# Hybrid layer: gated linear attention, multiscale pooling, squared-ReLU MLP, RMS norms

A Trainium2 kernel in Tile, and a series of changes to it. Each change is traced through the code, then its result is given.

One pass handles 16 meta tokens and 256 sequence tokens: the input projections, chunked gated linear attention, windowed pooling, the output projection and an eight-group MLP. The weights in `wts` arrive in 2048-column chunks, and `split` divides each into F32R high and low parts on ScalarE and VectorE; TensorE then accumulates three products per tile in PSUM. The small pieces of work, such as norms, gates, states, outputs and transposes, wait as closures in the list `side`, and `run_side` issues them in list order between groups of projection matmuls. Tile orders readers and writers from this code order, and each pool tag owns a fixed number of slots that its tiles take in first-write order. Tag `m` serves inputs, states and split activations in turn, tag `tmp` the short-lived attention and pooling tiles.

## The reference

~~~python
import jax, jax.numpy as jnp
from jax import lax
import numpy as np
D_MODEL = 2048
BATCH = 1
SEQ = 256
DEPTH = 1
N_META = 16
CHUNK = 64
MIX_WIDTH = D_MODEL
GLA_WIDTH = MIX_WIDTH // 2
POOL_WIDTH = MIX_WIDTH - GLA_WIDTH
GLA_HEADS = 4
GLA_DV = GLA_WIDTH // GLA_HEADS
GLA_DK = GLA_DV // 2
GLA_KW = GLA_HEADS * GLA_DK
GATE_RANK = 16
GATE_TAU = 16.0
POOL_WINDOWS = (2, 4, 8, 16)
POOL_GROUPS = len(POOL_WINDOWS)
POOL_GC = POOL_WIDTH // POOL_GROUPS
D_FF = 4 * D_MODEL
EPS = 1e-6
SPLIT_POINTS = (
    GLA_KW,
    2 * GLA_KW,
    2 * GLA_KW + GLA_WIDTH,
    2 * GLA_KW + 2 * GLA_WIDTH,
    2 * GLA_KW + 2 * GLA_WIDTH + GATE_RANK,
)
D_IN = 2 * GLA_KW + 2 * GLA_WIDTH + GATE_RANK + POOL_WIDTH
kernel_name = "hybrid_gla_multiscale_pool_meta"
def rmsnorm(x, w):
    xf = x.astype(jnp.float32)
    y = xf * lax.rsqrt(jnp.mean(xf * xf, axis=-1, keepdims=True) + EPS)
    return (y * w.astype(jnp.float32)).astype(x.dtype)
def gla_chunked(q, k, v, logg):
    B, T, H, DK = q.shape
    DV = v.shape[-1]
    N = T // CHUNK
    def chunks(a):
        return a.reshape(B, N, CHUNK, H, a.shape[-1]).transpose(0, 3, 1, 2, 4)
    q, k, v, logg = chunks(q), chunks(k), chunks(v), chunks(logg)
    G = jnp.cumsum(logg, axis=3)
    G_last = G[:, :, :, -1:, :]
    q_dec = q * jnp.exp(G)
    k_inv = k * jnp.exp(-G)
    causal = jnp.tril(jnp.ones((CHUNK, CHUNK), dtype=bool))
    scores = jnp.einsum('bhncd,bhnsd->bhncs', q_dec, k_inv)
    scores = jnp.where(causal, scores, 0.0)
    o_intra = jnp.einsum('bhncs,bhnsv->bhncv', scores, v)
    k_to_end = k * jnp.exp(G_last - G)
    dS = jnp.einsum('bhncd,bhncv->bhndv', k_to_end, v)
    decay = jnp.exp(G_last[:, :, :, 0, :])
    def step(S, inp):
        dec, ds = inp
        return dec[..., None] * S + ds, S
    S0 = jnp.zeros((B, H, DK, DV), jnp.float32)
    _, S_prev = lax.scan(step, S0, (decay.transpose(2, 0, 1, 3), dS.transpose(2, 0, 1, 3, 4)))
    S_prev = S_prev.transpose(1, 2, 0, 3, 4)
    o_inter = jnp.einsum('bhncd,bhndv->bhncv', q_dec, S_prev)
    o = o_intra + o_inter
    return o.transpose(0, 2, 3, 1, 4).reshape(B, T, H, DV)
def multiscale_pool(pu, pool_w, pool_scale):
    B, L, _ = pu.shape
    xg = pu.astype(jnp.float32).reshape(B, L, POOL_GROUPS, POOL_GC)
    cs = jnp.pad(jnp.cumsum(xg, axis=1), ((0, 0), (1, 0), (0, 0), (0, 0)))
    t = jnp.arange(L)
    win = jnp.array(POOL_WINDOWS, dtype=jnp.int32)
    lo = jnp.maximum(t[:, None] + 1 - win[None, :], 0)
    g_idx = jnp.arange(POOL_GROUPS)[None, :]
    window_sum = cs[:, 1:] - cs[:, lo, g_idx]
    count = (t[:, None] + 1 - lo).astype(jnp.float32)[None, :, :, None]
    y = window_sum / count - xg
    y = jnp.einsum('blgc,gcd->blgd', y, pool_w.astype(jnp.float32))
    return y.reshape(B, L, POOL_WIDTH) * pool_scale.astype(jnp.float32)
def hybrid_layer(h, norm1_w, w_in, gate_w2, gate_b, gla_norm_w, pool_w, pool_scale,
                 w_out, norm2_w, mlp_w1, mlp_w2):
    B, L, _ = h.shape
    u = rmsnorm(h, norm1_w)
    proj = u @ w_in
    q, k, v, r, glr, pu = jnp.split(proj, SPLIT_POINTS, axis=-1)
    g_raw = (glr @ gate_w2 + gate_b).astype(jnp.float32)
    logg = jax.nn.log_sigmoid(g_raw) / GATE_TAU
    pad = (-N_META) % CHUNK
    def heads(a, d):
        a = a.astype(jnp.float32).reshape(B, L, GLA_HEADS, d)
        return jnp.pad(a, ((0, 0), (pad, 0), (0, 0), (0, 0)))
    o = gla_chunked(heads(q, GLA_DK) * (GLA_DK ** -0.5), heads(k, GLA_DK),
                    heads(v, GLA_DV), heads(logg, GLA_DK))[:, pad:]
    o = rmsnorm(o, gla_norm_w)
    gate_out = jax.nn.silu(r.astype(jnp.float32)).reshape(B, L, GLA_HEADS, GLA_DV)
    o_gla = (o * gate_out).reshape(B, L, GLA_WIDTH)
    o_pool = multiscale_pool(pu, pool_w, pool_scale)
    mixed = jnp.concatenate([o_gla, o_pool], axis=-1).astype(h.dtype)
    h = h + mixed @ w_out
    z = rmsnorm(h, norm2_w) @ mlp_w1
    h = h + jnp.square(jax.nn.relu(z)) @ mlp_w2
    return h
def setup_inputs(seed: int = 0) -> dict:
    key = jax.random.key(seed)
    ks = jax.random.split(key, 16)
    f32 = jnp.float32
    nrm = lambda k, shape, s: jax.random.normal(k, shape, f32) * s
    return {
        "x": nrm(ks[0], (BATCH, SEQ, D_MODEL), 1.0),
        "meta_tokens": nrm(ks[1], (N_META, D_MODEL), 1.0),
        "norm1_w": 1.0 + nrm(ks[2], (DEPTH, D_MODEL), 0.02),
        "w_in": nrm(ks[3], (DEPTH, D_MODEL, D_IN), D_MODEL ** -0.5),
        "gate_w2": nrm(ks[4], (DEPTH, GATE_RANK, GLA_KW), GATE_RANK ** -0.5),
        "gate_b": nrm(ks[5], (DEPTH, GLA_KW), 0.1),
        "gla_norm_w": 1.0 + nrm(ks[6], (DEPTH, GLA_DV), 0.02),
        "pool_w": nrm(ks[7], (DEPTH, POOL_GROUPS, POOL_GC, POOL_GC), POOL_GC ** -0.5),
        "pool_scale": 1.0 + nrm(ks[8], (DEPTH, POOL_WIDTH), 0.1),
        "w_out": nrm(ks[9], (DEPTH, MIX_WIDTH, D_MODEL), MIX_WIDTH ** -0.5),
        "norm2_w": 1.0 + nrm(ks[10], (DEPTH, D_MODEL), 0.02),
        "mlp_w1": nrm(ks[11], (DEPTH, D_MODEL, D_FF), D_MODEL ** -0.5),
        "mlp_w2": nrm(ks[12], (DEPTH, D_FF, D_MODEL), D_FF ** -0.5),
        "final_norm_w": 1.0 + nrm(ks[13], (D_MODEL,), 0.02),
    }
def reference(x, meta_tokens, norm1_w, w_in, gate_w2, gate_b, gla_norm_w, pool_w,
              pool_scale, w_out, norm2_w, mlp_w1, mlp_w2, final_norm_w):
    B = x.shape[0]
    meta = jnp.broadcast_to(meta_tokens[None].astype(x.dtype), (B, N_META, D_MODEL))
    h = jnp.concatenate([meta, x], axis=1)
    for i in range(DEPTH):
        h = hybrid_layer(h, norm1_w[i], w_in[i], gate_w2[i], gate_b[i], gla_norm_w[i],
                         pool_w[i], pool_scale[i], w_out[i], norm2_w[i], mlp_w1[i], mlp_w2[i])
    h = rmsnorm(h, final_norm_w)
    return h[:, N_META:]
_drawn_inputs = setup_inputs
def setup_inputs(seed=0):
    import zlib
    import numpy as np
    out = dict(_drawn_inputs(seed))
    spreads = {}
    factors = {'norm1_w': 3.012,
     'gate_b': 3.486,
     'gla_norm_w': 20.308,
     'norm2_w': 10.806,
     'final_norm_w': 21.343,
     'pool_scale': 3.202}
    for name, (base, spread) in spreads.items():
        noise = np.random.default_rng([zlib.crc32(name.encode()), seed]).standard_normal(out[name].shape)
        drawn = base * np.exp(spread * noise) if base else spread * noise
        out[name] = __import__('jax').numpy.asarray(drawn.astype(out[name].dtype))
    for name, factor in factors.items():
        out[name] = (out[name] * factor).astype(out[name].dtype)
    return out
~~~

## The kernel

This version passes the check below.

~~~python
from contextlib import ExitStack
import concourse.bass as bass
import concourse.tile as tile
from concourse import mybir
from concourse._compat import with_exitstack
F32 = mybir.dt.float32
F32R = mybir.dt.float32r
I32 = mybir.dt.int32
AF = mybir.ActivationFunctionType
ALU = mybir.AluOpType
PSUM = bass.MemoryType.PSUM
P = 128
D = 2048
KD = D // P
S = 256
NT = S // P
META = 16
L = META + S
H = 4
DK = 128
DV = 256
RANK = 16
FF = 4 * D
GROUPS = 8
EPS = 1e-6
MAGIC = 0x5F3759DF
C_ID, C_TRI, C_AFT, C_ONE, C_MASK, C_MAFT = 0, 128, 256, 384, 512, 640
N_CONST = 656
@with_exitstack
def hybrid_gla_pool_kernel(
    ctx: ExitStack,
    tc: tile.TileContext,
    wts: bass.AP,
    xT: bass.AP,
    x: bass.AP,
    meta: bass.AP,
    w_glr: bass.AP,
    gate_w2: bass.AP,
    rows: bass.AP,
    cols: bass.AP,
    pool_w: bass.AP,
    const: bass.AP,
    out: bass.AP,
):
    nc = tc.nc
    act, dve, pe = nc.scalar, nc.vector, nc.tensor
    cp = ctx.enter_context(tc.tile_pool(name="cp", bufs=1))
    big = ctx.enter_context(tc.tile_pool(name="big", bufs=1))
    mp = ctx.enter_context(tc.tile_pool(name="mp", bufs=4))
    rawp = ctx.enter_context(tc.tile_pool(name="rawp", bufs=3))
    hip = ctx.enter_context(tc.tile_pool(name="hip", bufs=4))
    lop = ctx.enter_context(tc.tile_pool(name="lop", bufs=4))
    accp = ctx.enter_context(tc.tile_pool(name="accp", bufs=4, space=PSUM))
    gpp = ctx.enter_context(tc.tile_pool(name="gpp", bufs=4, space=PSUM))
    gstack = ctx.enter_context(ExitStack())
    gq = gstack.enter_context(tc.tile_pool(name="gq", bufs=1))
    gt = gstack.enter_context(tc.tile_pool(name="gt", bufs=4))
    def acc():
        return accp.tile([P, 512], F32, tag="acc", name="acc")
    def gp():
        return gpp.tile([P, 512], F32, tag="gp", name="gp")
    def split(raw, hi, lo):
        act.copy(out=hi, in_=raw)
        dve.tensor_tensor(out=lo, in0=raw, in1=hi.bitcast(F32), op=ALU.subtract)
    side = []
    def run_side(n=1):
        for _ in range(min(n, len(side))):
            side.pop(0)()
    def raw_chunk(ci, parts=1):
        raw = rawp.tile([P, 2048], F32, tag="raw", name="raw")
        n = 2048 // parts
        for i in range(parts):
            nc.sync.dma_start(out=raw[:, i * n : (i + 1) * n], in_=wts[ci, :, i * n : (i + 1) * n])
        return raw
    def halves(raw):
        res = []
        for hf in range(2):
            hi = hip.tile([P, 1024], F32R, tag="hi", name="hi")
            lo = lop.tile([P, 1024], F32R, tag="lo", name="lo")
            split(raw[:, hf * 1024 : (hf + 1) * 1024], hi, lo)
            res.append((hi, lo))
        return res
    cst = cp.tile([P, N_CONST], F32, name="cst")
    ident = cst[:, C_ID : C_ID + P]
    col = cp.tile([P, 24], F32, name="col")
    n2, psc = col[:, 0:16], col[:, 16:24]
    one = cp.tile([P, 1], F32, name="one")
    dve.memset(one, 1.0)
    warm = cp.tile([P, 1], F32, name="warm")
    act.activation(warm, one, AF.Exp)
    u_hi = big.tile([P, KD, L], F32R, tag="u_hi", name="u_hi")
    u_lo = big.tile([P, KD, L], F32R, tag="u_lo", name="u_lo")
    def load_x(k0, n):
        st = mp.tile([P, 4, L + 1], F32, tag="m", name="xTs")
        nc.sync.dma_start(out=st[:, :n], in_=xT[:, k0 : k0 + n, :])
        return st
    def make_u(k, st):
        w = st[:, L : L + 1]
        act.activation(u_hi[:, k, :], st[:, :L], AF.Copy, scale=w)
        dve.scalar_tensor_tensor(
            out=u_lo[:, k, :], in0=st[:, :L], scalar=w,
            in1=u_hi[:, k, :].bitcast(F32), op0=ALU.mult, op1=ALU.subtract,
        )
    glr_raw = gq.tile([P, KD * RANK], F32, name="glr_raw")
    g2 = gq.tile([48, 512], F32, name="g2")
    gb = gq.tile([P, 512], F32, name="gb")
    gnw = gq.tile([P, DV], F32, name="gnw")
    def rsqrt(dst, ssq, n, parts, w):
        v = cp.tile([P, w], F32, tag="rs_v", name="rs_v", bufs=2)[:parts]
        a = cp.tile([P, w], F32, tag="rs_a", name="rs_a", bufs=2)[:parts]
        dve.tensor_scalar(out=v, in0=ssq, scalar1=1.0 / n, scalar2=EPS, op0=ALU.mult, op1=ALU.add)
        dve.tensor_scalar(
            out=a.bitcast(I32), in0=v.bitcast(I32), scalar1=1, scalar2=None,
            op0=ALU.logical_shift_right,
        )
        dve.tensor_scalar(
            out=dst.bitcast(I32), in0=a.bitcast(I32), scalar1=-1, scalar2=MAGIC,
            op0=ALU.mult, op1=ALU.add,
        )
        for _ in range(3):
            dve.tensor_tensor(out=a, in0=v, in1=dst, op=ALU.mult)
            dve.scalar_tensor_tensor(out=a, in0=a, scalar=-0.5, in1=dst, op0=ALU.mult, op1=ALU.mult)
            dve.scalar_tensor_tensor(out=dst, in0=a, scalar=1.5, in1=dst, op0=ALU.add, op1=ALU.mult)
    ssq1 = cp.tile([P, 3], F32, name="ssq1")
    rstd = cp.tile([P, 3], F32, name="rstd")
    rbc = cp.tile([P, L], F32, name="rbc")
    def rms1():
        dve.memset(ssq1, 1.0)
        for t in range(3):
            n = P if t < 2 else META
            xn = mp.tile([P, D], F32, tag="m", name="xn")
            nc.sync.dma_start(out=xn[:n], in_=x[:, t, :] if t < 2 else meta)
            act.activation(xn[:n], xn[:n], AF.Square, accum_out=ssq1[:n, t : t + 1])
        rsqrt(rstd, ssq1, D, P, 3)
        ps = gp()
        for t in range(3):
            n = P if t < 2 else META
            o = META + t * P if t < 2 else 0
            dg = gt.tile([P, P], F32, tag="sm", name="dg")
            dve.tensor_scalar(
                out=dg[:n, :n], in0=ident[:n, :n], scalar1=rstd[:n, t : t + 1], scalar2=None, op0=ALU.mult
            )
            pe.matmul(ps[:, o : o + n], cst[:n, C_ONE : C_ONE + P], dg[:n, :n], start=True, stop=True)
        dve.tensor_copy(out=rbc, in_=ps[:, :L])
    def ws_strip(raws, lo_t, side=None):
        n = L - lo_t
        ps = [acc(), acc()]
        for c, raw in enumerate(raws):
            if callable(raw):
                raw = raw()
            for hf, (hi, lo) in enumerate(halves(raw)):
                for j in range(4):
                    k = c * 8 + hf * 4 + j
                    for m in range(2):
                        o = ps[m][:, :n]
                        cs = slice(j * 256 + m * P, j * 256 + (m + 1) * P)
                        pe.matmul(o, hi[:, cs], u_hi[:, k, lo_t:L], start=k == 0, stop=False)
                        pe.matmul(o, hi[:, cs], u_lo[:, k, lo_t:L], start=False, stop=False)
                        pe.matmul(o, lo[:, cs], u_hi[:, k, lo_t:L], start=False, stop=k == KD - 1)
                run_side()
        return [p[:, :n] for p in ps]
    def as_chunk(ps, ci, a_hi, a_lo, off, ks, k0, first, last):
        hs = halves(raw_chunk(ci))
        for j in range(4):
            hi, lo = hs[j // 2]
            cs = slice((j % 2) * 512, (j % 2 + 1) * 512)
            k = k0 + j
            for t in range(NT):
                ts = slice(off + t * P, off + (t + 1) * P)
                st, sp = first and j == 0, last and j == 3
                pe.matmul(ps[t], a_hi[:, k, ts], hi[:, cs], start=st, stop=False)
                pe.matmul(ps[t], a_hi[:, k, ts], lo[:, cs], start=False, stop=False)
                pe.matmul(ps[t], a_lo[:, k, ts], hi[:, cs], start=False, stop=sp)
            if j % 2:
                run_side()
    kp = [acc() for _ in range(H)]
    for c in range(4):
        raw = rawp.tile([P, 2048], F32, tag="raw", name="raw")
        xs = {}
        if c == 0:
            steps = ((0, 1), (1, 1), (2, 2))
        else:
            steps = ((0, 4),)
        for o, n in steps:
            st = load_x(4 * c + o, n)
            for j in range(n):
                xs[o + j] = st[:, j]
            nc.sync.dma_start(
                out=raw[:, o * 512 : (o + n) * 512], in_=wts[c, :, o * 512 : (o + n) * 512]
            )
        w = []
        for hf in range(2):
            hi = hip.tile([P, 1024], F32R, tag="hi", name="hi")
            lo = lop.tile([P, 1024], F32R, tag="lo", name="lo")
            for j in (2 * hf, 2 * hf + 1):
                make_u(4 * c + j, xs[j])
                cs = slice((j % 2) * 512, (j % 2 + 1) * 512)
                split(raw[:, j * 512 : (j + 1) * 512], hi[:, cs], lo[:, cs])
            w.append((hi, lo))
        for jj in ((0,), (1,), (2, 3)) if c == 0 else ((0, 1), (2, 3)) if c < 3 else ((0, 1, 2, 3),):
            for m in range(H):
                for j in jj:
                    k = 4 * c + j
                    hi, lo = w[j // 2]
                    o = kp[m][:, :L]
                    cs = slice((j % 2) * 512 + m * P, (j % 2) * 512 + (m + 1) * P)
                    pe.matmul(o, hi[:, cs], u_hi[:, k, :], start=k == 0, stop=False)
                    pe.matmul(o, hi[:, cs], u_lo[:, k, :], start=False, stop=False)
                    pe.matmul(o, lo[:, cs], u_hi[:, k, :], start=False, stop=k == KD - 1)
    ci = 4
    nc.sync.dma_start(out=glr_raw, in_=w_glr)
    nc.sync.dma_start(out=cst, in_=const)
    nc.sync.dma_start(out=col, in_=cols)
    nc.sync.dma_start(out=g2, in_=gate_w2)
    nc.sync.dma_start(out=gb, in_=rows[:, 0:512].partition_broadcast(P))
    nc.sync.dma_start(out=gnw, in_=rows[:, 512:768].partition_broadcast(P))
    kT = [gq.tile([P, L], F32, name=f"kT{h}") for h in range(H)]
    for m in range(H):
        if m % 2:
            dve.tensor_copy(out=kT[m], in_=kp[m][:, :L])
        else:
            act.copy(out=kT[m], in_=kp[m][:, :L])
    def norm_k():
        for m in range(H):
            dve.tensor_tensor(out=kT[m], in0=kT[m], in1=rbc, op=ALU.mult)
    side.append(rms1)
    side.append(norm_k)
    def ws_next(lo_t=0):
        nonlocal ci
        a, b = ci, ci + 1
        ci += 2
        return ws_strip([lambda: raw_chunk(a), lambda: raw_chunk(b)], lo_t)
    gl = gq.tile([P, KD, 48], F32R, name="gl")
    glr_v = glr_raw.rearrange("p (k c) -> p k c", c=RANK)
    dve.memset(gl.bitcast(F32), 0.0)
    act.copy(out=gl[:, :, 0:16], in_=glr_v)
    dve.tensor_tensor(
        out=gl[:, :, 32:48], in0=glr_v, in1=gl[:, :, 0:16].bitcast(F32), op=ALU.subtract
    )
    ps = acc()
    for k in range(KD):
        pe.matmul(ps[:48, :L], gl[:, k, :], u_hi[:, k, :], start=k == 0, stop=False)
        pe.matmul(ps[:48, :L], gl[:, k, :], u_lo[:, k, :], start=False, stop=k == KD - 1)
    glrT = gq.tile([48, L], F32, name="glrT")
    act.copy(out=glrT, in_=ps[:48, :L])
    lg = gq.tile([P, 3, 512], F32, name="lg")
    def log_gates():
        g = mp.tile([P, 3, 512], F32, tag="m", name="g")
        dve.memset(g[:, 2], 0.0)
        for t in (2, 0, 1):
            n = P if t < 2 else META
            o = META + t * P if t < 2 else 0
            ps = gp()
            pe.matmul(ps[:n], glrT[:, o : o + n], g2, start=True, stop=True)
            dve.scalar_tensor_tensor(
                out=g[:n, t], in0=ps[:n], scalar=rstd[:n, t : t + 1], in1=gb[:n], op0=ALU.mult, op1=ALU.add
            )
        act.activation(lg, g, AF.Abs)
        act.activation(lg, lg, AF.Exp, scale=-1.0)
        act.activation(lg, lg, AF.Ln, bias=1.0)
        dve.scalar_tensor_tensor(out=lg, in0=g, scalar=0.0, in1=lg, op0=ALU.min, op1=ALU.subtract)
    eG = [gq.tile([P, S], F32, name=f"eG{h}") for h in range(H)]
    ki = [gq.tile([P, S], F32, name=f"ki{h}") for h in range(H)]
    ke = [gq.tile([P, L], F32, name=f"ke{h}") for h in range(H)]
    ken = [gq.tile([P, 3 * DK], F32, name=f"ken{h}") for h in range(H)]
    def gates(h, t):
        hs = slice(h * DK, (h + 1) * DK)
        ps = gp()
        if t < 2:
            pe.matmul(ps[:, :256], lg[:, t, hs], cst[:, C_TRI : C_TRI + 256], start=True, stop=True)
            ts, us = slice(t * P, (t + 1) * P), slice(META + t * P, META + (t + 1) * P)
            act.activation(eG[h][:, ts], ps[:, 0:128], AF.Exp)
            act.activation(ki[h][:, ts], ps[:, 0:128], AF.Exp, scale=-1.0)
            act.activation(ke[h][:, us], ps[:, 128:256], AF.Exp)
        else:
            pe.matmul(
                ps[:, :META], lg[:META, 2, hs], cst[:META, C_MAFT : C_MAFT + META], start=True, stop=True
            )
            act.activation(ke[h][:, :META], ps[:, :META], AF.Exp)
            dve.tensor_tensor(out=ki[h], in0=kT[h][:, META:], in1=ki[h], op=ALU.mult)
            dve.tensor_tensor(out=ke[h], in0=kT[h], in1=ke[h], op=ALU.mult)
    def k_natural(h):
        ps = gp()
        for t in range(2):
            pe.transpose(ps[:, t * P : (t + 1) * P], ke[h][:, META + t * P : META + (t + 1) * P], ident)
        pe.transpose(ps[:META, 2 * P : 3 * P], ke[h][:, :META], ident)
        act.copy(out=ken[h][:, : 2 * P], in_=ps[:, : 2 * P])
        act.copy(out=ken[h][:META, 2 * P : 3 * P], in_=ps[:META, 2 * P : 3 * P])
    side.append(log_gates)
    for h in range(H):
        for t in range(3):
            side.append(lambda h=h, t=t: gates(h, t))
    for h in range(H):
        side.append(lambda h=h: k_natural(h))
    vn = [gq.tile([P if t < 2 else META, H * DV], F32, name=f"vn{t}") for t in range(3)]
    def values(i, p):
        vT = gt.tile([P, 544], F32, tag="tmp", name="vT")
        for m in range(2):
            dve.tensor_copy(out=vT[:, m * L : (m + 1) * L], in_=p[m])
        def back():
            for t in range(3):
                n = P if t < 2 else META
                o = META + t * P if t < 2 else 0
                ps = gp()
                for m in range(2):
                    pe.transpose(ps[:n, m * P : (m + 1) * P], vT[:, m * L + o : m * L + o + n], ident)
                act.activation(
                    vn[t][:, i * 256 : (i + 1) * 256], ps[:n, :256], AF.Copy, scale=rstd[:n, t : t + 1]
                )
        side.insert(0, back)
    for i in range(4):
        values(i, ws_next())
    qd = [gq.tile([P, S], F32, name=f"qd{h}") for h in range(H)]
    st_tiles = [mp.tile([P, 2, 4, DV], F32, tag="m", name=f"st{i}") for i in range(2)]
    st = [st_tiles[h // 2][:, h % 2] for h in range(H)]
    sc = [gq.tile([P, S], F32, name=f"sc{h}") for h in range(H)]
    gw = [gq.tile([P, H * DV], F32, name=f"gw{t}") for t in range(2)]
    ssqo = cp.tile([P, 2 * H], F32, name="ssqo")
    rso = cp.tile([P, 2 * H], F32, name="rso")
    def evac_q(h, p):
        dve.tensor_tensor(out=qd[h], in0=p, in1=rbc[:, META:], op=ALU.mult)
        dve.scalar_tensor_tensor(
            out=qd[h], in0=qd[h], scalar=float(DK) ** -0.5, in1=eG[h], op0=ALU.mult, op1=ALU.mult
        )
    def states(h):
        vs = slice(h * DV, (h + 1) * DV)
        ps = gp()
        pe.matmul(ps[:, :DV], ken[h][:META, 2 * P : 3 * P], vn[2][:, vs], start=True, stop=True)
        act.copy(out=st[h][:, 0], in_=ps[:, :DV])
        for c in range(3):
            t, r = c // 2, slice((c % 2) * 64, (c % 2) * 64 + 64)
            ps = gp()
            pe.matmul(ps[:, :DV], ken[h][r, t * P : (t + 1) * P], vn[t][r, vs], start=True, stop=True)
            dve.scalar_tensor_tensor(
                out=st[h][:, c + 1], in0=st[h][:, c], scalar=eG[h][:, c * 64 + 63 : c * 64 + 64],
                in1=ps[:, :DV], op0=ALU.mult, op1=ALU.add,
            )
    def scores(h):
        ps = gp()
        dve.memset(sc[h], 0.0)
        for t in range(2):
            ts = slice(t * P, (t + 1) * P)
            pe.matmul(ps[:, ts], ki[h][:, ts], qd[h][:, ts], start=True, stop=True)
        for t in range(2):
            ts = slice(t * P, (t + 1) * P)
            dve.copy_predicated(
                out=sc[h][:, ts], mask=cst[:, C_MASK : C_MASK + P].bitcast(I32), data=ps[:, ts]
            )
    def output(h, t):
        vs = slice(h * DV, (h + 1) * DV)
        ts = slice(t * P, (t + 1) * P)
        ps = gp()
        pe.matmul(ps[:, :DV], sc[h][:, ts], vn[t][:, vs], start=True, stop=False)
        for c in range(2):
            cs = slice(t * P + c * 64, t * P + c * 64 + 64)
            pe.matmul(
                ps[c * 64 : c * 64 + 64, :DV], qd[h][:, cs], st[h][:, 2 * t + c], start=False, stop=True
            )
        i = t * H + h
        junk = gt.tile([P, 544], F32, tag="tmp", name="junk")[:, :DV]
        act.activation(junk, ps[:, :DV], AF.Square, accum_out=ssqo[:, i : i + 1])
        dve.tensor_tensor(out=gw[t][:, vs], in0=ps[:, :DV], in1=gw[t][:, vs], op=ALU.mult)
    def evac_r(s, ps):
        for t in range(2):
            g = gw[t][:, s * 512 : (s + 1) * 512]
            act.activation(g, ps[t], AF.Silu, scale=rstd[:, t : t + 1])
            for h in range(2):
                dve.tensor_tensor(
                    out=g[:, h * DV : (h + 1) * DV], in0=g[:, h * DV : (h + 1) * DV], in1=gnw, op=ALU.mult
                )
    for i in range(2):
        p = ws_next(META)
        for m in range(2):
            evac_q(2 * i + m, p[m])
            side.append(lambda h=2 * i + m: states(h))
            side.append(lambda h=2 * i + m: scores(h))
    def evac_hl(hi, lo, ps):
        act.copy(out=hi, in_=ps)
        dve.tensor_tensor(out=lo, in0=ps, in1=hi.bitcast(F32), op=ALU.subtract)
    for s in range(2):
        rp = [acc(), acc()]
        for c in range(4):
            as_chunk(rp, ci, u_hi, u_lo, META, 4, 4 * c, c == 0, c == 3)
            ci += 1
        evac_r(s, rp)
        for h in (2 * s, 2 * s + 1):
            for t in range(2):
                side.append(lambda h=h, t=t: output(h, t))
    mg = []
    def gla_norm(t):
        rsqrt(rso[:, t * H : (t + 1) * H], ssqo[:, t * H : (t + 1) * H], DV, P, H)
        for h in range(H):
            vs = slice(h * DV, (h + 1) * DV)
            dve.tensor_scalar(
                out=gw[t][:, vs], in0=gw[t][:, vs], scalar1=rso[:, t * H + h : t * H + h + 1],
                scalar2=None, op0=ALU.mult,
            )
    def gla_T(t, b):
        if not mg:
            mg.append(mp.tile([P, 8, S], F32R, tag="m", name="mg_hi"))
            mg.append(mp.tile([P, 8, S], F32R, tag="m", name="mg_lo"))
        ps = gp()
        for j in range(4):
            k = b * 4 + j
            pe.transpose(ps[:, j * P : (j + 1) * P], gw[t][:, k * P : (k + 1) * P], ident)
        pv = ps.rearrange("p (j c) -> p j c", c=P)
        ts = slice(t * P, (t + 1) * P)
        evac_hl(mg[0][:, 4 * b : 4 * b + 4, ts], mg[1][:, 4 * b : 4 * b + 4, ts], pv)
    for t in range(2):
        side.append(lambda t=t: gla_norm(t))
    for t in range(2):
        for b in range(2):
            side.append(lambda t=t, b=b: gla_T(t, b))
    mo = []
    def pooling(g, p):
        pu = gt.tile([P, 2, L], F32, tag="tmp", name="pu")
        for m in range(2):
            dve.tensor_tensor(out=pu[:, m], in0=p[m], in1=rbc, op=ALU.mult)
        pw = gt.tile([P, 2, 256], F32, tag="pw", name="pw", bufs=2)
        nc.gpsimd.dma_start(out=pw, in_=pool_w[:, g])
        def rest():
            cur, lo = pu, 0
            for i in range(g + 1):
                w = 1 << i
                nxt = gt.tile([P, 2, L], F32, tag="tmp", name="win")
                lo += w
                dve.tensor_tensor(
                    out=nxt[:, :, lo:], in0=cur[:, :, lo:], in1=cur[:, :, lo - w : L - w], op=ALU.add
                )
                cur = nxt
            y = gt.tile([P, 2, L], F32, tag="tmp", name="y")
            dve.scalar_tensor_tensor(
                out=y[:, :, META:], in0=cur[:, :, META:], scalar=1.0 / (2 << g), in1=pu[:, :, META:],
                op0=ALU.mult, op1=ALU.subtract,
            )
            if not mo:
                mo.append(mp.tile([P, 8, S], F32R, tag="m", name="mo_hi"))
                mo.append(mp.tile([P, 8, S], F32R, tag="m", name="mo_lo"))
            for m in range(2):
                ps = gp()
                for k in range(2):
                    pe.matmul(
                        ps[:, :S], pw[:, k, m * P : (m + 1) * P], y[:, k, META:], start=k == 0, stop=k == 1
                    )
                c = 2 * g + m
                act.activation(mo[0][:, c], ps[:, :S], AF.Copy, scale=psc[:, c : c + 1])
                dve.scalar_tensor_tensor(
                    out=mo[1][:, c], in0=ps[:, :S], scalar=psc[:, c : c + 1],
                    in1=mo[0][:, c].bitcast(F32), op0=ALU.mult, op1=ALU.subtract,
                )
        return rest
    for g in range(4):
        p = ws_next()
        r = pooling(g, p)
        if g < 3:
            side.append(r)
        else:
            while side:
                side.pop(0)()
            r()
    gstack.close()
    lp = ctx.enter_context(tc.tile_pool(name="lp", bufs=1))
    zt = ctx.enter_context(tc.tile_pool(name="zt", bufs=3))
    h = lp.tile([P, NT, D], F32, name="h")
    for t in range(NT):
        nc.sync.dma_start(out=h[:, t, :], in_=x[:, t, :])
    fw = lp.tile([P, D], F32, name="fw")
    nc.gpsimd.dma_start(out=fw, in_=rows[:, 768 : 768 + D].partition_broadcast(P))
    ssq2 = cp.tile([P, NT, 4], F32, name="ssq2")
    rs2 = cp.tile([P, NT], F32, name="rs2")
    tot = cp.tile([P, NT], F32, name="tot")
    ssq3 = cp.tile([P, NT, 5], F32, name="ssq3")
    rs3 = cp.tile([P, NT], F32, name="rs3")
    u2_hi = big.tile([P, KD, S], F32R, tag="u_hi", name="u2_hi")
    u2_lo = big.tile([P, KD, S], F32R, tag="u_lo", name="u2_lo")
    def add_h(p, t, a, b, ssq=None):
        hs = h[:, t, a:b]
        dve.tensor_tensor(out=hs, in0=p, in1=hs, op=ALU.add)
        if ssq is not None:
            junk = zt.tile([P, 512], F32, tag="r", name="junk2")[:, : b - a]
            act.activation(junk, hs, AF.Square, accum_out=ssq)
    def make_u2(s, t):
        ps = gp()
        for j in range(4):
            k = 4 * s + j
            pe.transpose(ps[:, j * P : (j + 1) * P], h[:, t, k * P : (k + 1) * P], ident)
        ts = slice(t * P, (t + 1) * P)
        for j in range(4):
            k = 4 * s + j
            pj = ps[:, j * P : (j + 1) * P]
            act.activation(u2_hi[:, k, ts], pj, AF.Copy, scale=n2[:, k : k + 1])
            dve.scalar_tensor_tensor(
                out=u2_lo[:, k, ts], in0=pj, scalar=n2[:, k : k + 1],
                in1=u2_hi[:, k, ts].bitcast(F32), op0=ALU.mult, op1=ALU.subtract,
            )
    wo = {}
    for src, s in (("g", 0), ("g", 1), ("o", 0), ("o", 1), ("g", 2), ("o", 2), ("g", 3), ("o", 3)):
        if src == "g":
            wo[s] = [acc(), acc()]
        a = mg if src == "g" else mo
        for c in range(2):
            as_chunk(wo[s], ci, a[0], a[1], 0, 4, 4 * c, src == "g" and c == 0, src == "o" and c == 1)
            ci += 1
        if src == "o":
            for t in range(NT):
                add_h(wo[s][t], t, s * 512, (s + 1) * 512, ssq2[:, t, s : s + 1])
            for t in range(NT):
                side.append(lambda s=s, t=t: make_u2(s, t))
    for t in range(NT):
        dve.tensor_reduce(out=tot[:, t : t + 1], in_=ssq2[:, t, :], axis=mybir.AxisListType.X, op=ALU.add)
    rsqrt(rs2, tot, D, P, NT)
    dve.tensor_tensor(out=rs2, in0=rs2, in1=rs2, op=ALU.mult)
    rz = {}
    def mlp1(g):
        nonlocal ci
        z_hi = mp.tile([P, 8, S], F32R, tag="m", name="z_hi")
        z_lo = mp.tile([P, 8, S], F32R, tag="m", name="z_lo")
        rz[g] = (z_hi, z_lo)
        for s in range(2):
            ps = [acc(), acc()]
            for c in range(4):
                as_chunk(ps, ci, u2_hi, u2_lo, 0, 4, 4 * c, c == 0, c == 3)
                ci += 1
            for t in range(NT):
                r = zt.tile([P, 512], F32, tag="r", name="r")
                act.activation(r, ps[t], AF.Relu, scale=rs2[:, t : t + 1])
                q = zt.tile([P, 512], F32, tag="q", name="q")
                dve.scalar_tensor_tensor(
                    out=q, in0=ps[t], scalar=0.0, in1=r, op0=ALU.max, op1=ALU.mult
                )
                def turn(s=s, t=t, q=q):
                    pt = gp()
                    for j in range(4):
                        pe.transpose(pt[:, j * P : (j + 1) * P], q[:, j * P : (j + 1) * P], ident)
                    pv = pt.rearrange("p (j c) -> p j c", c=P)
                    ts = slice(t * P, (t + 1) * P)
                    evac_hl(z_hi[:, 4 * s : 4 * s + 4, ts], z_lo[:, 4 * s : 4 * s + 4, ts], pv)
                side.append(turn)
    def mlp2(g):
        nonlocal ci
        z_hi, z_lo = rz.pop(g)
        for s in range(4):
            ps = [acc(), acc()]
            for c in range(2):
                as_chunk(ps, ci, z_hi, z_lo, 0, 4, 4 * c, c == 0, c == 1)
                ci += 1
            for t in range(NT):
                add_h(ps[t], t, s * 512, (s + 1) * 512)
    mlp1(0)
    for g in range(1, GROUPS):
        mlp1(g)
        mlp2(g - 1)
    z_hi, z_lo = rz.pop(GROUPS - 1)
    e_hi = big.tile([P, KD, S], F32R, tag="u_hi", name="e_hi").rearrange("p k c -> p (k c)")
    e_lo = big.tile([P, KD, S], F32R, tag="u_lo", name="e_lo").rearrange("p k c -> p (k c)")
    def finish(t, n):
        dve.tensor_reduce(out=tot[:, t : t + 1], in_=ssq3[:, t, :n], axis=mybir.AxisListType.X, op=ALU.add)
        rsqrt(rs3[:, t : t + 1], tot[:, t : t + 1], D, P, 1)
        for s in range(4):
            hs = h[:, t, s * 512 : (s + 1) * 512]
            if s % 2:
                act.activation(hs, hs, AF.Copy, scale=rs3[:, t : t + 1])
            else:
                dve.tensor_scalar(out=hs, in0=hs, scalar1=rs3[:, t : t + 1], scalar2=None, op0=ALU.mult)
            nc.sync.dma_start(out=out[t * P : (t + 1) * P, s * 512 : (s + 1) * 512], in_=hs)
    tail = []
    for s in range(4):
        ws = []
        for c in range(2):
            raw = raw_chunk(ci)
            ci += 1
            if s == 2:
                for hf in range(2):
                    o = c * 2048 + hf * 1024
                    hi, lo = e_hi[:, o : o + 1024], e_lo[:, o : o + 1024]
                    split(raw[:, hf * 1024 : (hf + 1) * 1024], hi, lo)
                    ws.append((hi, lo))
            else:
                ws += halves(raw)
        tail.append(ws)
        todo = ((0, (s,)), (1, (s,))) if s < 2 else () if s == 2 else ((0, (2, 3)), (1, (2, 3)))
        for t, strips in todo:
            for q in strips:
                parts = 2 if (t, q) == (1, 3) else 1
                w = 512 // parts
                for i in range(parts):
                    ps = acc()
                    for k in range(8):
                        hi, lo = tail[q][k // 2]
                        cs = slice((k % 2) * 512 + i * w, (k % 2) * 512 + (i + 1) * w)
                        ts = slice(t * P, (t + 1) * P)
                        pe.matmul(ps[:, :w], z_hi[:, k, ts], hi[:, cs], start=k == 0, stop=False)
                        pe.matmul(ps[:, :w], z_hi[:, k, ts], lo[:, cs], start=False, stop=False)
                        pe.matmul(ps[:, :w], z_lo[:, k, ts], hi[:, cs], start=False, stop=k == 7)
                    a = q * 512 + i * w
                    add_h(ps[:, :w], t, a, a + w, ssq3[:, t, q + i : q + i + 1])
                    dve.tensor_tensor(
                        out=h[:, t, a : a + w], in0=h[:, t, a : a + w], in1=fw[:, a : a + w], op=ALU.mult
                    )
            if s == 3:
                finish(t, 4 + t)
def _weights(np, w_in, w_out, w1, w2):
    def ws(a):
        n = a.shape[1] // 256
        b = a.reshape(2, 8, P, n, 256).transpose(3, 0, 2, 1, 4)
        return b.reshape(n * 2, P, 2048)
    def st(a):
        c, n = a.shape[0] // 512, a.shape[1] // 512
        b = a.reshape(c, 4, P, n, 512).transpose(3, 0, 2, 1, 4)
        return b.reshape(n, c, P, 2048)
    parts = [st(w_in[:, 512:1024]).reshape(-1, P, 2048), ws(w_in[:, 1024:2048]), ws(w_in[:, 0:512])]
    parts.append(st(w_in[:, 2048:3072]).reshape(-1, P, 2048))
    parts.append(ws(w_in[:, 3088:4112]))
    o = st(w_out)
    for s, half in ((0, 0), (1, 0), (0, 1), (1, 1), (2, 0), (2, 1), (3, 0), (3, 1)):
        parts.append(o[s, 2 * half : 2 * half + 2])
    a, b = st(w1), st(w2)
    def m1(g):
        parts.append(a[2 * g : 2 * g + 2].reshape(-1, P, 2048))
    def m2(g):
        parts.append(b[:, 2 * g : 2 * g + 2].reshape(-1, P, 2048))
    m1(0)
    for g in range(1, GROUPS):
        m1(g)
        m2(g - 1)
    m2(GROUPS - 1)
    return np.concatenate(parts, axis=0)
def _constants(np):
    c = np.zeros((P, N_CONST), np.float32)
    i = np.arange(P)
    same = (i[:, None] // 64) == (i[None, :] // 64)
    upto = same & (i[:, None] <= i[None, :])
    c[:, C_ID : C_ID + P] = np.eye(P)
    c[:, C_TRI : C_TRI + P] = upto / 16.0
    c[:, C_AFT : C_AFT + P] = (same & (i[:, None] > i[None, :])) / 16.0
    c[:, C_ONE : C_ONE + P] = 1.0
    c[:, C_MASK : C_MASK + P] = upto
    j = np.arange(META)
    c[:META, C_MAFT : C_MAFT + META] = (j[:, None] > j[None, :]) / 16.0
    return c
def kernel(**inputs):
    import numpy as np
    import concourse.bacc as bacc
    from concourse.bass_utils import run_bass_kernel_spmd
    f = {n: np.asarray(a) for n, a in inputs.items()}
    x, meta = f["x"][0], f["meta_tokens"]
    w_in = f["w_in"][0]
    seq = np.concatenate([meta, x], axis=0)
    g2 = np.zeros((48, 512), np.float32)
    g2[0:16] = f["gate_w2"][0]
    g2[32:48] = f["gate_w2"][0]
    arrays = {
        "wts": _weights(np, w_in, f["w_out"][0], f["mlp_w1"][0], f["mlp_w2"][0]),
        "xT": np.concatenate([seq, f["norm1_w"]], axis=0).T.reshape(KD, P, L + 1).transpose(1, 0, 2),
        "x": x.reshape(NT, P, D).transpose(1, 0, 2),
        "meta": meta,
        "w_glr": w_in[:, 3072:3088].reshape(KD, P, RANK).transpose(1, 0, 2).reshape(P, KD * RANK),
        "gate_w2": g2,
        "rows": np.concatenate([f["gate_b"][0], f["gla_norm_w"][0], f["final_norm_w"]])[None, :],
        "cols": np.concatenate(
            [f["norm2_w"][0].reshape(KD, P).T,
             f["pool_scale"][0].reshape(8, P).T], axis=1),
        "pool_w": f["pool_w"][0].reshape(4, 2, P, 256).transpose(2, 0, 1, 3),
        "const": _constants(np),
    }
    arrays = {f"in_{n}": np.ascontiguousarray(a) for n, a in arrays.items()}
    nc = bacc.Bacc("TRN2", target_bir_lowering=False, num_devices=1)
    args = [
        nc.dram_tensor(n, a.shape, mybir.dt.from_np(a.dtype), kind="ExternalInput").ap()
        for n, a in arrays.items()
    ]
    args.append(nc.dram_tensor("out_0", (S, D), F32, kind="ExternalOutput").ap())
    with tile.TileContext(nc) as tc:
        hybrid_gla_pool_kernel(tc, *args)
    r = run_bass_kernel_spmd(nc, [arrays], core_ids=[0])
    return np.asarray(r.results[0]["out_0"]).reshape(1, S, D)
~~~

## The check

Each version is built for the chip and then run in the instruction-level simulator with its race detector on. The run must end, and the outputs must be finite and agree with the reference within bounds. A version can fail by a data race (a PSUM bank conflict among them), a semaphore race, a deadlock, NaN or inf, wrong values, a read of memory that it has not written, or a refusal by the build. The simulator fills memory that was never written with NaN and refuses most reads of bytes that still belong to an earlier tile. Tile gives a tile its slot at its first write; tiles of one tag take their slots in the order in which the code first writes them, while other ready work may be reordered; a deadlock over slots is found when the kernel is built.

## Change 1, to the kernel above

~~~diff
--- before.py
+++ after.py
@@ -63,7 +63,7 @@
         act.copy(out=hi, in_=raw)
         dve.tensor_tensor(out=lo, in0=raw, in1=hi.bitcast(F32), op=ALU.subtract)
     side = []
-    def run_side(n=1):
+    def run_side(n=2):
         for _ in range(min(n, len(side))):
             side.pop(0)()
     def raw_chunk(ci, parts=1):
@@ -157,7 +157,7 @@
                         pe.matmul(o, hi[:, cs], u_hi[:, k, lo_t:L], start=k == 0, stop=False)
                         pe.matmul(o, hi[:, cs], u_lo[:, k, lo_t:L], start=False, stop=False)
                         pe.matmul(o, lo[:, cs], u_hi[:, k, lo_t:L], start=False, stop=k == KD - 1)
-                run_side()
+            run_side()
         return [p[:, :n] for p in ps]
     def as_chunk(ps, ci, a_hi, a_lo, off, ks, k0, first, last):
         hs = halves(raw_chunk(ci))
@@ -171,8 +171,7 @@
                 pe.matmul(ps[t], a_hi[:, k, ts], hi[:, cs], start=st, stop=False)
                 pe.matmul(ps[t], a_hi[:, k, ts], lo[:, cs], start=False, stop=False)
                 pe.matmul(ps[t], a_lo[:, k, ts], hi[:, cs], start=False, stop=sp)
-            if j % 2:
-                run_side()
+        run_side()
     kp = [acc() for _ in range(H)]
     for c in range(4):
         raw = rawp.tile([P, 2048], F32, tag="raw", name="raw")
@@ -243,42 +242,47 @@
         pe.matmul(ps[:48, :L], gl[:, k, :], u_lo[:, k, :], start=False, stop=k == KD - 1)
     glrT = gq.tile([48, L], F32, name="glrT")
     act.copy(out=glrT, in_=ps[:48, :L])
-    lg = gq.tile([P, 3, 512], F32, name="lg")
+    lg = [gq.tile([P if t < 2 else META, 512], F32, name=f"lg{t}") for t in range(3)]
     def log_gates():
-        g = mp.tile([P, 3, 512], F32, tag="m", name="g")
-        dve.memset(g[:, 2], 0.0)
-        for t in (2, 0, 1):
+        gs = []
+        for t in range(3):
             n = P if t < 2 else META
             o = META + t * P if t < 2 else 0
             ps = gp()
             pe.matmul(ps[:n], glrT[:, o : o + n], g2, start=True, stop=True)
+            g = gt.tile([P, 544], F32, tag="tmp", name="g")[:n, :512]
             dve.scalar_tensor_tensor(
-                out=g[:n, t], in0=ps[:n], scalar=rstd[:n, t : t + 1], in1=gb[:n], op0=ALU.mult, op1=ALU.add
-            )
-        act.activation(lg, g, AF.Abs)
-        act.activation(lg, lg, AF.Exp, scale=-1.0)
-        act.activation(lg, lg, AF.Ln, bias=1.0)
-        dve.scalar_tensor_tensor(out=lg, in0=g, scalar=0.0, in1=lg, op0=ALU.min, op1=ALU.subtract)
+                out=g, in0=ps[:n], scalar=rstd[:n, t : t + 1], in1=gb[:n], op0=ALU.mult, op1=ALU.add
+            )
+            act.activation(lg[t], g, AF.Abs)
+            gs.append(g)
+        for t in range(3):
+            act.activation(lg[t], lg[t], AF.Exp, scale=-1.0)
+        for t in range(3):
+            act.activation(lg[t], lg[t], AF.Ln, bias=1.0)
+            dve.scalar_tensor_tensor(
+                out=lg[t], in0=gs[t], scalar=0.0, in1=lg[t], op0=ALU.min, op1=ALU.subtract
+            )
     eG = [gq.tile([P, S], F32, name=f"eG{h}") for h in range(H)]
     ki = [gq.tile([P, S], F32, name=f"ki{h}") for h in range(H)]
     ke = [gq.tile([P, L], F32, name=f"ke{h}") for h in range(H)]
     ken = [gq.tile([P, 3 * DK], F32, name=f"ken{h}") for h in range(H)]
-    def gates(h, t):
+    def gates(h):
         hs = slice(h * DK, (h + 1) * DK)
-        ps = gp()
-        if t < 2:
-            pe.matmul(ps[:, :256], lg[:, t, hs], cst[:, C_TRI : C_TRI + 256], start=True, stop=True)
+        for t in range(2):
+            ps = gp()
+            pe.matmul(ps[:, :256], lg[t][:, hs], cst[:, C_TRI : C_TRI + 256], start=True, stop=True)
             ts, us = slice(t * P, (t + 1) * P), slice(META + t * P, META + (t + 1) * P)
             act.activation(eG[h][:, ts], ps[:, 0:128], AF.Exp)
             act.activation(ki[h][:, ts], ps[:, 0:128], AF.Exp, scale=-1.0)
             act.activation(ke[h][:, us], ps[:, 128:256], AF.Exp)
-        else:
-            pe.matmul(
-                ps[:, :META], lg[:META, 2, hs], cst[:META, C_MAFT : C_MAFT + META], start=True, stop=True
-            )
-            act.activation(ke[h][:, :META], ps[:, :META], AF.Exp)
-            dve.tensor_tensor(out=ki[h], in0=kT[h][:, META:], in1=ki[h], op=ALU.mult)
-            dve.tensor_tensor(out=ke[h], in0=kT[h], in1=ke[h], op=ALU.mult)
+        ps = gp()
+        pe.matmul(
+            ps[:, :META], lg[2][:, hs], cst[:META, C_MAFT : C_MAFT + META], start=True, stop=True
+        )
+        act.activation(ke[h][:, :META], ps[:, :META], AF.Exp)
+        dve.tensor_tensor(out=ki[h], in0=kT[h][:, META:], in1=ki[h], op=ALU.mult)
+        dve.tensor_tensor(out=ke[h], in0=kT[h], in1=ke[h], op=ALU.mult)
     def k_natural(h):
         ps = gp()
         for t in range(2):
@@ -288,8 +292,7 @@
         act.copy(out=ken[h][:META, 2 * P : 3 * P], in_=ps[:META, 2 * P : 3 * P])
     side.append(log_gates)
     for h in range(H):
-        for t in range(3):
-            side.append(lambda h=h, t=t: gates(h, t))
+        side.append(lambda h=h: gates(h))
     for h in range(H):
         side.append(lambda h=h: k_natural(h))
     vn = [gq.tile([P if t < 2 else META, H * DV], F32, name=f"vn{t}") for t in range(3)]
~~~

The change has `run_side` pop two entries once per chunk, merges the three `gates` entries per head into one, and splits `lg` and `g` into per-block tiles, with `g` in tag `tmp`. Two things are to be checked: whether `log_gates`' three `g` tiles and the `vT` tiles fit the four `tmp` slots in code order, and whether `gates(h)` is issued before `evac_q` reads `eG[h]`.

`gt` has `bufs=4`, and `g` is allocated as `[P, 544]`, the shape of `vT`. The first value strip pops `rms1` and `norm_k` after one chunk, `log_gates` and `gates(0)` after the other. In code order `tmp` is first written by three `g` tiles and then, once `ws_next()` has returned, by `vT`: four tiles, four slots. The last reader of each `g` is the `ALU.min` operation inside `log_gates`, so the second `vT` waits only on earlier code. Each `vT` is read by its `back`, which `side.insert(0, back)` makes the next entry popped. For the meta block `g` and `lg[2]` have 16 rows, all written.

The second strip pops `back`, `gates(1)`, `gates(2)` and `gates(3)`. `evac_q` is first called after the fifth strip, so every `eG[h]` is written before it.

In the pool phase the first strip pops the last four `output` entries before any `pu` exists. The third strip pops both waiting `rest` entries before the third `pu` and `pw` are written.

Verdict: it passes the check.

Result: the version passed the check.

## Change 2, to the kernel above

~~~diff
--- before.py
+++ after.py
@@ -86,7 +86,12 @@
     n2, psc = col[:, 0:16], col[:, 16:24]
     one = cp.tile([P, 1], F32, name="one")
     dve.memset(one, 1.0)
-    warm = cp.tile([P, 1], F32, name="warm")
+    warm = cp.tile([P, 512], mybir.dt.bfloat16, name="warm")
+    dve.memset(warm, 1.0)
+    ps = gp()
+    for _ in range(9):
+        pe.matmul(ps, warm[:, :P], warm, start=True, stop=True)
+    warm = cp.tile([P, 1], F32, name="warm1")
     act.activation(warm, one, AF.Exp)
     u_hi = big.tile([P, KD, L], F32R, tag="u_hi", name="u_hi")
     u_lo = big.tile([P, KD, L], F32R, tag="u_lo", name="u_lo")
@@ -101,20 +106,16 @@
             out=u_lo[:, k, :], in0=st[:, :L], scalar=w,
             in1=u_hi[:, k, :].bitcast(F32), op0=ALU.mult, op1=ALU.subtract,
         )
-    glr_raw = gq.tile([P, KD * RANK], F32, name="glr_raw")
-    g2 = gq.tile([48, 512], F32, name="g2")
-    gb = gq.tile([P, 512], F32, name="gb")
+    early = gq.tile([P, 768], F32, tag="gw0", name="early")
+    glr_raw, gb = early[:, 512:], early[:, :512]
+    g2 = gq.tile([48, 512], F32, tag="gw1", name="g2")
     gnw = gq.tile([P, DV], F32, name="gnw")
     def rsqrt(dst, ssq, n, parts, w):
         v = cp.tile([P, w], F32, tag="rs_v", name="rs_v", bufs=2)[:parts]
         a = cp.tile([P, w], F32, tag="rs_a", name="rs_a", bufs=2)[:parts]
         dve.tensor_scalar(out=v, in0=ssq, scalar1=1.0 / n, scalar2=EPS, op0=ALU.mult, op1=ALU.add)
         dve.tensor_scalar(
-            out=a.bitcast(I32), in0=v.bitcast(I32), scalar1=1, scalar2=None,
-            op0=ALU.logical_shift_right,
-        )
-        dve.tensor_scalar(
-            out=dst.bitcast(I32), in0=a.bitcast(I32), scalar1=-1, scalar2=MAGIC,
+            out=dst.bitcast(I32), in0=v.bitcast(I32), scalar1=-0.5, scalar2=float(MAGIC),
             op0=ALU.mult, op1=ALU.add,
         )
         for _ in range(3):
@@ -122,6 +123,7 @@
             dve.scalar_tensor_tensor(out=a, in0=a, scalar=-0.5, in1=dst, op0=ALU.mult, op1=ALU.mult)
             dve.scalar_tensor_tensor(out=dst, in0=a, scalar=1.5, in1=dst, op0=ALU.add, op1=ALU.mult)
     ssq1 = cp.tile([P, 3], F32, name="ssq1")
+    dve.memset(ssq1, 1.0)
     rstd = cp.tile([P, 3], F32, name="rstd")
     rbc = cp.tile([P, L], F32, name="rbc")
     def rms1():
~~~

The change adds nine bf16 warm-up matmuls, places `glr_raw`, `gb` and `g2` under tags `gw0` and `gw1`, and forms the `rsqrt` seed in one `tensor_scalar`. Two things are to be checked: whether every reader of `early` and `g2` precedes the first writes of `gw`, and whether multiplying the integer view by -0.5 and adding `float(MAGIC)` gives a seed that three iterations refine sufficiently.

Two DMAs fill `early[:, 512:]` and `early[:, :512]`. The two instructions that read `glr_raw`, to fill `gl`, come before the first value strip. `gb` and `g2` are read only in `log_gates`, the third entry of `side`; the first value strip calls `run_side()` four times and pops it. `gw` is first written in `evac_r`, after six strips and four further chunks. The releases of `early` and `g2` therefore depend only on earlier code, and the single slot of each tag passes on.

`v` is positive, and VectorE computes in fp32 after converting integers, as the Trainium skill's VectorE page states. Rounding the bits, `float(MAGIC)` (to a multiple of 128) and the sum shifts the seed by under 200 units of 2^-23, about 2e-5. The seed formula's own error is near 0.035. Each iteration maps an error e to about 1.5e²: 1.8e-3, 5e-6, 4e-11, the last below fp32 rounding.

The nine matmuls read a `warm` filled by `dve.memset`, and their `gp` tile has no reader, so its slot frees after the ninth.

Verdict: it passes the check.

Result: the version passed the check.

## Change 3, on top of change 1

~~~diff
--- before.py
+++ after.py
@@ -63,7 +63,7 @@
         act.copy(out=hi, in_=raw)
         dve.tensor_tensor(out=lo, in0=raw, in1=hi.bitcast(F32), op=ALU.subtract)
     side = []
-    def run_side(n=2):
+    def run_side(n=1):
         for _ in range(min(n, len(side))):
             side.pop(0)()
     def raw_chunk(ci, parts=1):
~~~

The change lowers the default of `run_side` from two entries to one, with its calls still once per chunk in `ws_strip` and `as_chunk`. Two things are to be checked: whether each `gates(h)` is issued before `evac_q` reads `eG[h]`, and whether the `pu` tiles awaiting `rest` leave a `tmp` slot for every `junk` tile of the `output` entries queued ahead of them.

Each strip now pops two entries. `rms1` and `norm_k` go in the first; with a `back` inserted in front after each value strip, strips two to five also pop `log_gates`, `gates(0)`, `gates(1)` and `gates(2)`, and the sixth pops `gates(3)`. `evac_q` serves heads 0 and 1 after the fifth strip, 2 and 3 after the sixth. Every `eG[h]` is issued in time.

The eight `r` chunks pop one entry each, through `states(2)`. Seventeen entries then wait: `scores(2)`, `states(3)`, `scores(3)`, eight `output`, six `gla_` entries. Four pool strips pop eight, ending with `output(2, 0)`, while four `pu` tiles are written. All four `tmp` slots hold a `pu`.

`while side:` then issues `output(2, 1)`, whose `junk` needs a `tmp` slot. A `pu` frees only when its `rest` has computed `y`. The first `rest` stands nine places behind, and its `win` follows `junk` in the tag's first-write order. `junk` waits for a `pu`, the `pu` for `rest`, `rest` for `win`, `win` for `junk`. The third `pw` also waits, since the two slots are freed only by the first two `rest`.

Verdict: it deadlocks.

Result: the version deadlocked.

~~~text
DeadlockException: Deadlock detected!
Tile pw_2158 (needed by I-2159, InstDMACopy from kernel.py::423) is waiting for a slot of tag 'pw' (without tag= or offset=, a tile's tag is its name) of pool 'gt' (bufs=2); all of that tag's slots are held by pw_1885, pw_2021.
Tile hi_2548 (needed by I-2550, InstTensorCopy from kernel.py::63) is waiting for a slot of tag 'hi' (without tag= or offset=, a tile's tag is its name) of pool 'hip' (bufs=4); all of that tag's slots are held by hi_2478, hi_2482, hi_2512, hi_2516.
Tile junk_2301 (needed by I-2302, InstActivation from kernel.py::364) is waiting for a slot of tag 'tmp' of pool 'gt' (bufs=4); all of that tag's slots are held by pu_1882, pu_2018, pu_2155, pu_2292.
[cut]
~~~

## Change 4, on top of change 1

~~~diff
--- before.py
+++ after.py
@@ -157,7 +157,7 @@
                         pe.matmul(o, hi[:, cs], u_hi[:, k, lo_t:L], start=k == 0, stop=False)
                         pe.matmul(o, hi[:, cs], u_lo[:, k, lo_t:L], start=False, stop=False)
                         pe.matmul(o, lo[:, cs], u_hi[:, k, lo_t:L], start=False, stop=k == KD - 1)
-            run_side()
+                run_side()
         return [p[:, :n] for p in ps]
     def as_chunk(ps, ci, a_hi, a_lo, off, ks, k0, first, last):
         hs = halves(raw_chunk(ci))
~~~

The change moves `run_side()` in `ws_strip` inside the loop over halves, so each strip pops up to eight `side` entries instead of four. Two things are to be checked: whether each entry popped earlier still follows in code order the writes that it reads, and whether `mg_hi`, `mg_lo`, `mo_hi` and `mo_lo` obtain `m` slots without waiting on readers of `st_tiles` issued later.

The first value strip now makes four `run_side()` calls and pops eight entries: `rms1`, `norm_k`, `log_gates`, four `gates`, `k_natural(0)`. `rms1` writes `rstd` and `rbc` for the next two, `log_gates` writes `lg` for `gates`, and `gates` writes `ke` for `k_natural`; `side.pop(0)` keeps that order. `cst`, `kT` and `glrT` are written before the strip. The last `back` is popped in the first query strip, before `states(0)` is queued. The first pool strip pops four `output`, two `gla_norm` and two `gla_T`, in the order of their use of `gw`.

`mp` has `bufs=4`. Its first six `m` tiles after `xn` are first written in the order two `st_tiles`, `mg_hi`, `mg_lo`, `mo_hi`, `mo_lo`. The first four take slots of `xTs` and `xn`, whose readers end with `rms1`. `mo_hi` and `mo_lo` are first written by the first `rest`, popped in the second pool strip, and need the slots of `st_tiles`. The readers of those are `states` and `output`: four `output` entries go during the second `r` group, four at the start of the first pool strip. All precede that `rest`.

Verdict: it passes the check.

Result: the version passed the check.

## Change 5, on top of change 4

~~~diff
--- before.py
+++ after.py
@@ -157,7 +157,7 @@
                         pe.matmul(o, hi[:, cs], u_hi[:, k, lo_t:L], start=k == 0, stop=False)
                         pe.matmul(o, hi[:, cs], u_lo[:, k, lo_t:L], start=False, stop=False)
                         pe.matmul(o, lo[:, cs], u_hi[:, k, lo_t:L], start=False, stop=k == KD - 1)
-                run_side()
+            run_side()
         return [p[:, :n] for p in ps]
     def as_chunk(ps, ci, a_hi, a_lo, off, ks, k0, first, last):
         hs = halves(raw_chunk(ci))
@@ -171,7 +171,8 @@
                 pe.matmul(ps[t], a_hi[:, k, ts], hi[:, cs], start=st, stop=False)
                 pe.matmul(ps[t], a_hi[:, k, ts], lo[:, cs], start=False, stop=False)
                 pe.matmul(ps[t], a_lo[:, k, ts], hi[:, cs], start=False, stop=sp)
-        run_side()
+            if j % 2:
+                run_side()
     kp = [acc() for _ in range(H)]
     for c in range(4):
         raw = rawp.tile([P, 2048], F32, tag="raw", name="raw")
~~~

The change calls `run_side()` once per chunk in `ws_strip` instead of once per half, and after every second `j` in `as_chunk` instead of once at its end. Two things are to be checked: whether `make_u2` writes each part of `u2_hi` and `u2_lo` before `mlp1` reads it, and whether every `turn` is issued before `mlp2` reads its `z_hi` and `z_lo`.

`as_chunk` now calls `run_side()` after `j` 1 and `j` 3, up to four entries per chunk. In the `w_out` loop each `src == "o"` pass queues `make_u2(s, 0)` and `make_u2(s, 1)` behind the `add_h` calls that write their columns of `h`, and the next chunk pops both after `j` 1. For `s` 3 that next chunk is the first of `mlp1(0)`, which reads `k` 0 to 3. The pair writes `k` 12 to 15, read by the fourth chunk.

Each half of `mlp1` queues two `turn` entries. The first half's pair is popped in the second half's first chunk. The second half's pair is popped in the first chunk of what follows: `mlp1(1)` for group 0, `mlp2(g - 1)` for the others. `mlp2(g)` is called after `mlp1(g + 1)`, and the tail reads group 7 after `mlp2(6)`, so all four `turn` entries precede each read.

Strips pop up to four entries each. The last four `output` go before the first `pu`, and the third pool strip pops both queued `rest` before the third `pu`.

Verdict: it passes the check.

Result: the version passed the check.
